# A change to a kernel

A Trainium2 kernel in raw Bass. Each change is traced through the code before it is run; then its result is given, and at the end why.

## The inputs

From the reference program:

~~~python
D_MODEL = 2048
BATCH = 1
SEQ = 256
DEPTH = 2
GRID_W = 64
CTX_LEN = 256
N_MIXERS = 2
MIXER_MLA = 0
MIXER_FOURIER = 1
N_MLA_LAYERS = (DEPTH + 1) // 2
N_FNO_LAYERS = DEPTH // 2
N_HEADS = 16
Q_LORA = 512
KV_LORA = 512
QK_NOPE = 128
QK_ROPE = 64
V_DIM = 128
ROPE_BASE = 10000.0
Q_BLOCK = 128
SM_SCALE = (QK_NOPE + QK_ROPE) ** -0.5
FNO_GROUPS = 8
FNO_GROUP_DIM = D_MODEL // FNO_GROUPS
D_FF = 5632
CONV_W = 3
NORM_EPS = 1e-6
N_MOD = 6
kernel_name = "hybrid_mla_fnet_convffn_dit"
_drawn_inputs = setup_inputs
def setup_inputs(seed: int = 0) -> dict:
    key = jax.random.key(seed)
    ks = jax.random.split(key, 20)
    nrm = jax.random.normal
    f32 = jnp.float32
    D = D_MODEL
    return {
        "x": nrm(ks[0], (BATCH, SEQ, D), f32),
        "c": nrm(ks[1], (BATCH, D), f32),
        "ctx": nrm(ks[2], (BATCH, CTX_LEN, D), f32),
        "c_ctx": nrm(ks[3], (D,), f32),
        "ada_w": nrm(ks[4], (DEPTH, D, N_MOD * D), f32) * D ** -0.5,
        "ada_b": nrm(ks[5], (DEPTH, N_MOD * D), f32) * 0.02,
        "norm1_g": 1.0 + 0.02 * nrm(ks[6], (DEPTH, D), f32),
        "norm2_g": 1.0 + 0.02 * nrm(ks[7], (DEPTH, D), f32),
        "mla_w_dqkv": nrm(ks[8], (N_MLA_LAYERS, D, Q_LORA + KV_LORA + QK_ROPE), f32) * D ** -0.5,
        "mla_q_norm_g": 1.0 + 0.02 * nrm(ks[9], (N_MLA_LAYERS, Q_LORA), f32),
        "mla_kv_norm_g": 1.0 + 0.02 * nrm(ks[10], (N_MLA_LAYERS, KV_LORA), f32),
        "mla_w_uq": nrm(ks[11], (N_MLA_LAYERS, Q_LORA, N_HEADS * (QK_NOPE + QK_ROPE)), f32) * Q_LORA ** -0.5,
        "mla_w_ukv": nrm(ks[12], (N_MLA_LAYERS, KV_LORA, N_HEADS * (QK_NOPE + V_DIM)), f32) * KV_LORA ** -0.5,
        "mla_w_o": nrm(ks[13], (N_MLA_LAYERS, N_HEADS * V_DIM, D), f32) * (N_HEADS * V_DIM) ** -0.5,
        "fno_w": nrm(ks[14], (N_FNO_LAYERS, D, D), f32) * D ** -0.5,
        "ffn_w_up": nrm(ks[15], (DEPTH, D, 2 * D_FF), f32) * D ** -0.5,
        "ffn_conv_w": nrm(ks[16], (DEPTH, CONV_W, 2 * D_FF), f32) * CONV_W ** -0.5,
        "ffn_conv_b": nrm(ks[17], (DEPTH, 2 * D_FF), f32) * 0.02,
        "ffn_w_down": nrm(ks[18], (DEPTH, D_FF, D), f32) * D_FF ** -0.5,
        "final_norm_g": 1.0 + 0.02 * nrm(ks[19], (D,), f32),
    }
def setup_inputs(seed=0):
    import zlib
    import numpy as np
    out = dict(_drawn_inputs(seed))
    spreads = {}
    factors = {'norm1_g': 6.941,
     'norm2_g': 2.841,
     'mla_q_norm_g': 8.0,
     'mla_kv_norm_g': 8.0,
     'ffn_conv_b': 3.589,
     'final_norm_g': 2.922}
    for name, (base, spread) in spreads.items():
        noise = np.random.default_rng([zlib.crc32(name.encode()), seed]).standard_normal(out[name].shape)
        drawn = base * np.exp(spread * noise) if base else spread * noise
        out[name] = __import__('jax').numpy.asarray(drawn.astype(out[name].dtype))
    for name, factor in factors.items():
        out[name] = (out[name] * factor).astype(out[name].dtype)
    return out
~~~

## The kernel

This version passes the check below. Parts that the changes do not touch are left out, as marked.

~~~python
from contextlib import ExitStack
import numpy as np
import concourse.bass as bass
from concourse import mybir
P = 128
D = 2048
KT = D // P
SEQ = 256
NTOK = 2 * SEQ
HEADS = 16
LORA = 512
LT = LORA // P
ROPE = 64
VD = 128
SM_SCALE = (128 + ROPE) ** -0.5
EPS = 1e-6
# ... lines 17 to 21 left out
RING = 4
# ... lines 23 to 30 left out
QUARTERS = 4
# ... lines 32 to 34 left out
C_KR = 4 * QUARTERS
C_HEAD = C_KR + 2
N_HEAD = 2 * HEADS
C_WO = C_HEAD + N_HEAD
# ... lines 39 to 50 left out
def backbone(nc, xT, ctxT, cond, ada_late, ada_b, gains, lat_gains, early_w, weights, conv, consts, rope,
# ... lines 52 to 55 left out
    with es:
        base = -(-nc.sbuf_base // 64) * 64
        room = nc.sbuf_usable_end - base
        es.enter_context(nc.sbuf_tensor("arena", [P, (room - 64) // 4], f32))
# ... lines 60 to 82 left out
        sq = place("sq", [P, NTOK])
# ... lines 84 to 163 left out
        bank = [es.enter_context(nc.psum_tensor(f"bank{i}", [P, 512], f32)) for i in range(8)]
        sem = lambda name: es.enter_context(nc.semaphore(name))
        raw_in = [sem(f"raw_in{s}") for s in range(RING)]
        ada_in = [sem(f"ada_in{s}") for s in range(ARING)]
        early_in = [sem(f"early_in{s}") for s in range(EARLY_RING)]
        x_in, ctx_in = [[sem(f"{n}_in{r}") for r in range(4)] for n in ("x", "ctx")]
        cond_in, const_in, small_in, conv_in, dft_in = (
            sem(n) for n in ("cond_in", "const_in", "small_in", "conv_in", "dft_in"))
        stored = sem("stored")
        hi_done, lo_done, chunk_used = sem("hi_done"), sem("lo_done"), sem("chunk_used")
        silu_c_done, silu_zero, silu_ready, ada_used, early_used = (
            sem("silu_c_done"), sem("silu_zero"), sem("silu_ready"), sem("ada_used"), sem("early_used"))
        rows_out, rows_turned = sem("rows_out"), sem("rows_turned")
        ada_rows, ada_turned = sem("ada_rows"), sem("ada_turned")
        acc_cleared, ada_summed, mod_done, scl_done = (
            sem("acc_cleared"), sem("ada_summed"), sem("mod_done"), sem("scl_done"))
        sq_done, sqt_done, norm_summed, var_done, std_done, rstd_done = (
            sem(n) for n in ("sq_done", "sqt_done", "norm_summed", "var_done", "std_done", "rstd_done"))
        sq0_done, lat_sq, lat_done, xr_done = sem("sq0_done"), sem("lat_sq"), sem("lat_done"), sem("xr_done")
        pre_done, h_hi_done, h_ready = sem("pre_done"), sem("h_hi_done"), sem("h_ready")
        lat_pre, lat_hi, lat_ready = sem("lat_pre"), sem("lat_hi"), sem("lat_ready")
        kr_taken, kr_rot, kr_step, kr_hi_done, kr_ready, kr_zero = (
            sem("kr_taken"), sem("kr_rot"), sem("kr_step"), sem("kr_hi_done"), sem("kr_ready"), sem("kr_zero"))
        tile_done, tile_taken, y_done, y_free = sem("tile_done"), sem("tile_taken"), sem("y_done"), sem("y_free")
        v_done, v_hi_done, v_taken, kn_done, kn_hi_done, kn_taken, qn_hi_done, qn_taken = (
            sem(n) for n in ("v_done", "v_hi_done", "v_taken", "kn_done", "kn_hi_done", "kn_taken", "qn_hi_done",
                             "qn_taken"))
        rq_taken, cos_done, rot_done, sin_done, rope_done, qr_hi_done, qr_ready = (
            sem(n) for n in ("rq_taken", "cos_done", "rot_done", "sin_done", "rope_done", "qr_hi_done", "qr_ready"))
        s_done, negmax_done, exp_done, rinv_done, diag_done = (
            sem(n) for n in ("s_done", "negmax_done", "exp_done", "rinv_done", "diag_done"))
        t_done, pt_hi_done, pt_ready, o_done, o_hi_done, o_taken = (
            sem(n) for n in ("t_done", "pt_hi_done", "pt_ready", "o_done", "o_hi_done", "o_taken"))
        mid_done, left_done, silu_done, gated, a_hi_done, a_ready = (
            sem(n) for n in ("mid_done", "left_done", "silu_done", "gated", "a_hi_done", "a_ready"))
        dft_hi_done, dft_ready, ab_done, ab_hi_done, ab_ready, f_hi_done = (
            sem(n) for n in ("dft_hi_done", "dft_ready", "ab_done", "ab_hi_done", "ab_ready", "f_hi_done"))
        T_UP0, T_DFT = 4, 4 + 2 * FT
        T_UP1 = T_DFT + KT
        Y_WO, Y_FFN0 = 0, KT
        Y_FNO, Y_FFN1 = Y_FFN0 + 2 * KT, Y_FFN0 + 3 * KT
        NRM_KV, NRM_Q, NRM_L0F, NRM_L1, NRM_L1F, NRM_OUT = 2, 3, 4, 5, 6, 7
        H_L0F, H_L1, H_L1F, H_OUT = 32, 48, 64, 80
        SQ_ADDS = KT - 1
        FOURIER_AT = (5, 9, 13)
        PART_ADA = (0, 1, 4, 5)
        MOD_G2 = (MODS_EARLY + 4, MODS_EARLY + 8)
        def one(ap):
            return ap.rearrange("p o n -> p (o n)")
        def row(t, i):
# ... lines 214 to 220 left out
        def head_chunk(n):
            return C_HEAD + 3 + 2 * n
        def value_chunk(j):
            return head_chunk(2 * j - 2) + 1 if j else C_HEAD
        def rope_chunk(j):
            return head_chunk(2 * j - 1) if j else C_HEAD + 1
        def kq_chunk(m):
            return head_chunk(m - 1) + (m - 1) % 2 if m else C_HEAD + 2
# ... lines 229 to 231 left out
        def _(sp):
# ... lines 233 to 237 left out
            def follow_split(c, slot):
                if isinstance(c, int) and c + RING >= N_CHUNKS:
                    return
                sp.wait_ge(lo_done, c + 1)
# ... lines 242 to 271 left out
            follow_split(C_KR - RING, 0)
            follow_split(C_KR - RING + 1, 1)
# ... lines 274 to 276 left out
            for c in range(C_KR - RING + 2, C_HEAD + 7):
# ... lines 278 to 299 left out
            def ffn(c0, layer):
# ... lines 301 to 327 left out
                if layer == 0:
                    sp.wait_ge(chunk_used, c2)
# ... lines 330 to 347 left out
        def _(pool):
            def residual_squares(round_, after):
# ... lines 350 to 352 left out
                pool.tensor_copy(sq[:, 0:SEQ], sqt[:, 0, :]).then_inc(sq_done, 1)
                for m in range(1, KT - 1):
                    pool.wait_ge(sqt_done, t0 + m + 1)
                    pool.wait_ge(sq_done, a0 + m)
                    pool.tensor_tensor(sq[:, 0:SEQ], sq[:, 0:SEQ], sqt[:, m % 2, :], ALU.add).then_inc(sq_done, 1)
            residual_squares(0, (o_taken, 1 + HEADS))
            residual_squares(1, (norm_summed, NRM_L0F + 1))
            residual_squares(2, (norm_summed, NRM_L1 + 1))
            residual_squares(3, (norm_summed, NRM_L1F + 1))
        @block.scalar
        def _(act):
            def split(c, rounds):
                slot = rounds % RING
                act.wait_ge(raw_in[slot], 4 * (c - slot) + 16)
                if not (isinstance(c, int) and c < RING):
                    act.wait_ge(chunk_used, c - RING + 1)
                act.copy(w_hi[:, slot, :], raw[:, slot, :]).then_inc(hi_done, 1)
# ... lines 370 to 374 left out
            def std(k, cols):
                act.wait_ge(var_done, k)
                act.activation(rstd[:, 0:cols], rstd[:, 0:cols], ACT.Sqrt).then_inc(std_done, 1)
# ... lines 378 to 405 left out
                    split(4 * g + 1, 4 * g + 1)
                first_ready(g)
                for j in range(4):
                    first_hi(g, j)
                if g == QUARTERS - 1:
                    split(4 * g, 4 * g)
                    split(4 * g + 1, 4 * g + 1)
                split(4 * g + 2, 4 * g + 2)
                split(4 * g + 3, 4 * g + 3)
                for j in range(4, 2 * QK):
                    first_hi(g, j)
            def cq_square(t):
                act.wait_ge(chunk_used, C_KR - 2 + 2 * (t // 2))
                act.activation(cq_sq[:, t, :], cq_bank(t), ACT.Square).then_inc(lat_sq, 1)
            for t in range(LT):
                act.wait_ge(lat_done, t + 1)
                act.activation(acc0[:, t * NTOK:(t + 1) * NTOK], bank[t][:, :], ACT.Square).then_inc(lat_sq, 1)
            split(C_KR, C_KR)
            split(C_KR + 1, C_KR + 1)
            for t in range(LT):
                cq_square(t)
# ... lines 427 to 437 stand in the diff
                act.wait_ge(lat_pre, LT + m + 1)
                act.copy(cq_hi[:, m, :], cq[:, m, :]).then_inc(lat_hi, 1)
            def keys_turned():
                act.wait_ge(kr_step, 3)
                act.copy(kr_hi[0:ROPE, 0, :], kro[0:ROPE, :]).then_inc(kr_hi_done, 1)
                act.copy(kr_hi[ROPE:P, 1, :], kro[ROPE:P, :]).then_inc(kr_hi_done, 1)
            def v_high(j, e):
                act.wait_ge(*((chunk_used, value_chunk(j) + 1) if e else (v_done, j + 1)))
                act.copy(v_hi[:, j % 2, 2 * e:2 * e + 2, :], bank[B_V[e]][:, :].rearrange("p (t n) -> p t n", t=2))\
                    .then_inc(v_hi_done, 1)
            def keys_high(m):
                act.wait_ge(kn_done, m + 1)
                act.copy(kn_hi[:, m % 2, :], bank[B_K][:, :]).then_inc(kn_hi_done, 1)
            def queries_high(m):
                act.wait_ge(chunk_used, kq_chunk(m) + 1)
                act.mul(qn_hi[:, m % 2, :], bank[B_Q][:, 0:SEQ], SM_SCALE).then_inc(qn_hi_done, 1)
            def rope_take(j):
                act.wait_ge(chunk_used, rope_chunk(j) + 1)
                act.copy(qraw[:, :], bank[B_R][:, 0:SEQ]).then_inc(rq_taken, 1)
            def rope_high(j):
                act.wait_ge(rope_done, j + 1)
                act.copy(qr_hi[:, j % 2, :], tq[:, :]).then_inc(qr_hi_done, 1)
            def exps(n):
                for qt in range(2):
                    act.wait_ge(negmax_done, 2 * n + qt + 1)
                    act.activation(prob[:, qt, :], bank[4 + qt][:, :], ACT.Exp, bias=negmax[:, qt:qt + 1],
                                   accum_out=psum_row[:, qt:qt + 1]).then_inc(exp_done, 1)
            def diagonals(n):
                act.wait_ge(rinv_done, n + 1)
                for qt in range(2):
                    act.mul(diag[:, qt, :], ident, rinv[:, qt:qt + 1]).then_inc(diag_done, 1)
            def probs_high(n):
                for qt in range(2):
                    act.wait_ge(t_done, 2 * n + qt + 1)
                    act.copy(pt_hi[:, :, qt * P:(qt + 1) * P], bank[6 + qt][:, :].rearrange("p (t n) -> p t n", t=4))\
                        .then_inc(pt_hi_done, 1)
            def out_high(n):
                act.wait_ge(o_done, n + 1)
                act.copy(row(h_hi, n), bank[3][:, 0:SEQ]).then_inc(o_hi_done, 1)
            def head_split(c):
                if c <= C_WO + 3:
                    split(c, c)
            def ada_rows_out(b):
                act.wait_ge(ada_summed, b + 1)
                for n in range(ADA_BLOCKS[b][1]):
# ... lines 483 to 494 stand in the diff
            for n in range(HEADS):
                c, more, j = head_chunk(n), n + 1 < HEADS, n // 2 + 1
                diagonals(n)
                if n % 2 and more:
                    rope_take(j)
                if n:
                    out_high(n - 1)
                if n == HEADS // 2:
                    ada_rows_out(0)
                if n % 2:
                    head_split(c + 4)
                if more:
                    keys_high(n + 1)
                if n % 2 and more:
                    rope_high(j)
                if more:
                    queries_high(n + 1)
                if n % 2 == 0:
                    head_split(c + 4)
                probs_high(n)
# ... lines 515 to 522 left out
            def load_sqrt():
                act.activation(warm[:, :], ones[:, 0:1], ACT.Sqrt)
# ... lines 525 to 551 left out
            def ffn(c0, T0, P0, Y0, layer, after):
                def pair(c, T, Pn, f, j, s):
                    split(c + 4, c0)
                    split(c + 5, c0 + 1)
                    for g in range(2):
                        act.wait_ge(chunk_used, c + 2 * g + 2)
# ... lines 558 to 586 left out
                for c in range(c3 + 4, c3 + 28):
                    if c < N_CHUNKS:
                        split(c, c)
                    if 2 * (c - c3 - 4) >= 3 * (m + 1):
                        residual_square(Y0 + KT, 2 * layer + 1, (norm_summed, after), m)
                        m += 1
                for m in range(m, KT):
                    residual_square(Y0 + KT, 2 * layer + 1, (norm_summed, after), m)
# ... lines 595 to 616 left out
            square(C_FNO, Y_FNO, 2, (norm_summed, NRM_L1 + 1))
# ... lines 618 to 621 left out
        def _(dve):
            def split(c, slot):
                dve.wait_ge(hi_done, c + 1)
                dve.tensor_tensor(w_lo[:, slot, :], raw[:, slot, :], w_hi[:, slot, :].bitcast(f32), ALU.subtract)\
                    .then_inc(lo_done, 1)
# ... lines 627 to 634 left out
            def ada_step(b, k, e, a):
# ... lines 636 to 638 left out
                if isinstance(a, int) and a in (ADA_AT[B_DQKV], ADA_AT[B_HEADS]):
                    dve.tensor_scalar(acc[:, :], ada[:, slot, :], col, None, ALU.mult).then_inc(ada_used, 1)
                    return
                dve.wait_ge(ada_used, a - width + 1)
                dve.scalar_tensor_tensor(acc[:, :], ada[:, slot, :], col, acc[:, :], ALU.mult, ALU.add)\
                    .then_inc(ada_used, 1)
            def mods(b):
                first, n = ADA_BLOCKS[b]
                dve.wait_ge(ada_turned, b + 1)
                for i in range(n):
                    out, bias = [m[:, first + i, :].rearrange("p (q t) -> p t q", t=4) for m in (mod, bias_s)]
                    op = dve.tensor_tensor(out, bank[7][:, i * KT:(i + 1) * KT].rearrange("p (t q) -> p t q", t=4), bias,
                                           ALU.add)
                op.then_inc(mod_done, 1)
            def scales(i, scale, gain, need):
                dve.wait_ge(mod_done, need)
                dve.scalar_tensor_tensor(scl[:, i, :], scale, 1.0, gain_s[:, gain, :], ALU.add, ALU.mult)\
                    .then_inc(scl_done, 1)
            def invert(k, cols):
                dve.wait_ge(std_done, k)
# ... lines 659 to 668 left out
            def variance(cols, n):
                dve.tensor_scalar(rstd[:, 0:cols], bank[6][:, 0:cols], 1.0 / n, EPS, ALU.mult, ALU.add)\
                    .then_inc(var_done, 1)
            def first_mods(g):
# ... lines 673 to 675 left out
                dve.tensor_tensor(mod_c[:, :, ks], first[:, :, ks, 1], bias_s[:, 0:2, ks], ALU.add).then_inc(mod_done, 1)
                dve.tensor_tensor(mod[:, 0:2, ks], first[:, :, ks, 0], bias_s[:, 0:2, ks], ALU.add).then_inc(mod_done, 1)
                for i, md in ((1, mod_c), (0, mod)):
                    dve.wait_ge(mod_done, 2 * g + 2 - i)
                    dve.scalar_tensor_tensor(scl[:, i, ks], md[:, SC1, ks], 1.0, gain_s[:, 0, ks], ALU.add, ALU.mult)\
                        .then_inc(scl_done, 1)
                dve.wait_ge(scl_done, 2 * g + 2)
            def normalised(g, j):
                k, context = tile_of(g, j)
                dst, src, cols = (ctx_s, ctx_s, slice(0, SEQ)) if context else (h_pre, x, slice(SEQ, NTOK))
                dve.tensor_tensor(dst[:, k, :], src[:, k, :], rstd[:, cols], ALU.mult).then_inc(xr_done, 1)
            def first_lo(g, j):
                k, context = tile_of(g, j)
                dst, src, hi_part = (hc_lo, ctx_s, hc_hi) if context else (h_lo, h_pre, h_hi)
                dve.wait_ge(pre_done, 2 * QK * g + j + 1)
                lo_of(dst[:, k, :], src[:, k, :], hi_part[:, k, :], h_ready)
            def kr_take():
                dve.wait_ge(chunk_used, C_HEAD)
                dve.tensor_copy(kro[:, :], bank[7][:, :]).then_inc(kr_taken, 1)
            def kr_turn():
                dve.wait_ge(kr_rot, 1)
                dve.tensor_tensor(krt[:, :], bank[7][:, 0:SEQ], sin, ALU.mult).then_inc(kr_step, 1)
                dve.tensor_tensor(kro[:, SEQ:NTOK], kro[:, SEQ:NTOK], cos, ALU.mult).then_inc(kr_step, 1)
                dve.wait_ge(kr_step, 2)
                dve.tensor_tensor(kro[:, SEQ:NTOK], kro[:, SEQ:NTOK], krt[:, :], ALU.add).then_inc(kr_step, 1)
            def kr_low():
                dve.wait_ge(kr_hi_done, 1)
                lo_of(kr_lo[0:ROPE, 0, :], kro[0:ROPE, :], kr_hi[0:ROPE, 0, :], kr_ready)
                dve.wait_ge(kr_hi_done, 2)
# ... lines 705 to 710 stand in the diff
            dve.wait_ge(norm_summed, 2)
            variance(NTOK, D)
            invert(1, NTOK)
            for g in range(QUARTERS):
                for j in range(2 * QK):
                    normalised(g, j)
            dve.wait_ge(small_in, 16 * 4)
            for g in range(QUARTERS):
                first_mods(g)
                if g < QUARTERS - 1:
                    split(4 * g, 0)
                    split(4 * g + 1, 1)
                for j in range(4):
                    first_lo(g, j)
                if g == QUARTERS - 1:
                    split(4 * g, 0)
                    split(4 * g + 1, 1)
                split(4 * g + 2, 2)
                split(4 * g + 3, 3)
                for j in range(4, 2 * QK):
                    first_lo(g, j)
            split(C_KR, C_KR % RING)
            split(C_KR + 1, (C_KR + 1) % RING)
            dve.wait_ge(norm_summed, NRM_KV + 1)
            variance(NTOK, LORA)
            split(C_HEAD, C_HEAD % RING)
            kv_normalise()
            split(C_HEAD + 1, (C_HEAD + 1) % RING)
# ... lines 739 to 755 stand in the diff
            def v_low(j, e):
                dve.wait_ge(v_hi_done, 2 * j + e + 1)
                lo_of(v_lo[:, j % 2, 2 * e:2 * e + 2, :], bank[B_V[e]][:, :].rearrange("p (t n) -> p t n", t=2),
                      v_hi[:, j % 2, 2 * e:2 * e + 2, :], v_taken)
            def keys_low(m):
                dve.wait_ge(kn_hi_done, m + 1)
                lo_of(kn_lo[:, m % 2, :], bank[B_K][:, :], kn_hi[:, m % 2, :], kn_taken)
            def queries_low(m):
                dve.wait_ge(qn_hi_done, m + 1)
                dve.scalar_tensor_tensor(qn_lo[:, m % 2, :], bank[B_Q][:, 0:SEQ], SM_SCALE,
                                         qn_hi[:, m % 2, :].bitcast(f32), ALU.mult, ALU.subtract).then_inc(qn_taken, 1)
            def rope_cos(j):
                dve.wait_ge(rq_taken, j + 1)
                dve.scalar_tensor_tensor(tq[:, :], qraw[:, :], SM_SCALE, cos, ALU.mult, ALU.mult).then_inc(cos_done, 1)
            def rope_sin(j):
                dve.wait_ge(rot_done, j + 1)
                dve.wait_ge(cos_done, j + 1)
                dve.scalar_tensor_tensor(qraw[:, :], bank[B_R][:, 0:SEQ], SM_SCALE, sin, ALU.mult, ALU.mult)\
                    .then_inc(sin_done, 1)
                dve.wait_ge(sin_done, j + 1)
                dve.tensor_tensor(tq[:, :], tq[:, :], qraw[:, :], ALU.add).then_inc(rope_done, 1)
            def rope_low(j):
                dve.wait_ge(qr_hi_done, j + 1)
                lo_of(qr_lo[:, j % 2, :], tq[:, :], qr_hi[:, j % 2, :], qr_ready)
            def maximum(n, qt):
                dve.wait_ge(s_done, 2 * n + qt + 1)
                dve.reduce_max(negmax[:, qt:qt + 1], bank[4 + qt][:, :], axis=AX.X, negate=True).then_inc(negmax_done, 1)
            def inverse(n):
                dve.wait_ge(exp_done, 2 * n + 2)
                dve.reciprocal(rinv[:, :], psum_row[:, :]).then_inc(rinv_done, 1)
            def probs_low(n, qt):
                dve.wait_ge(pt_hi_done, 2 * n + qt + 1)
                lo_of(pt_lo[:, :, qt * P:(qt + 1) * P], bank[6 + qt][:, :].rearrange("p (t n) -> p t n", t=4),
                      pt_hi[:, :, qt * P:(qt + 1) * P], pt_ready)
            def out_low(n):
                dve.wait_ge(o_hi_done, n + 1)
                lo_of(row(h_lo, n), bank[3][:, 0:SEQ], row(h_hi, n), o_taken)
            def head_split(c):
                if c <= C_WO + 3:
                    split(c, c % RING)
# ... lines 796 to 810 stand in the diff
            maximum(0, 1)
            for n in range(HEADS):
                c, more, j, a = head_chunk(n), n + 1 < HEADS, n // 2 + 1, 4 * (n // 2)
                inverse(n)
                if n % 2 == 0:
                    if n == HEADS // 2:
                        dve.wait_ge(ada_summed, 1)
                    head_ada(a)
                    if n:
                        out_low(n - 1)
                    if more:
                        keys_low(n + 1)
                    if n == HEADS // 2:
                        mods(0)
                    if more:
                        queries_low(n + 1)
                    head_ada(a + 1)
                    probs_low(n, 0)
                    probs_low(n, 1)
                    head_split(c + 4)
                    if n + 2 < HEADS:
# ... lines 832 to 840 left out
                else:
                    head_ada(a + 3)
                    out_low(n - 1)
                    if more:
                        rope_cos(j)
                    head_split(c + 4)
                    if more:
                        keys_low(n + 1)
                        rope_sin(j)
                        queries_low(n + 1)
                        rope_low(j)
# ... lines 852 to 862 left out
            def residual(m, e, gate, *after):
# ... lines 864 to 866 left out
                dve.scalar_tensor_tensor(xm, bank[4 + e][:, 0:SEQ], g, xm, ALU.mult, ALU.add).then_inc(y_free, 1)
            def square(c0, b, gate):
                with dve.Fori(0, KT // 2) as i:
                    for t in range(2):
# ... lines 871 to 873 left out
                        residual(m, t, gate, chunk_used, c + 2)
                        split(c + 5, (c0 + 2 * t + 1) % RING)
            def norm(k, n_sum):
                dve.wait_ge(norm_summed, n_sum + 1)
                dve.tensor_scalar(rstd[:, 0:SEQ], bank[6][:, 0:SEQ], 1.0 / D, EPS, ALU.mult, ALU.add)\
                    .then_inc(var_done, 1)
                invert(k, SEQ)
            def normed(k, n_sum, h0, i, shift, results=None, between=None):
# ... lines 882 to 884 left out
                for m in range(KT + 2):
                    if m < KT:
                        dve.scalar_tensor_tensor(h_pre[:, m, :], x[:, m, :], scl[:, i, m:m + 1], rstd[:, 0:SEQ],
                                                 ALU.mult, ALU.mult).then_inc(pre_done, 1)
                    if m >= 2:
                        j = m - 2
                        dve.wait_ge(h_hi_done, h0 + j + 1)
                        dve.scalar_tensor_tensor(h_lo[:, j, :], h_pre[:, j, :], mod[:, shift, j:j + 1],
                                                 h_hi[:, j, :].bitcast(f32), ALU.add, ALU.subtract).then_inc(h_ready, 1)
                    if between:
                        between(m)
            def ffn(c0, T0, P0, layer):
                dve.wait_ge(conv_in, 16 * (layer + 1))
                def pair(c, Pn, f, j, s):
                    split(c + 4, c0 % RING)
                    split(c + 5, (c0 + 1) % RING)
                    for g in range(2):
# ... lines 902 to 904 left out
                        dve.scalar_tensor_tensor(v[:, 1:SEQ], b[:, 0:SEQ - 1], t[:, :, 0], v[:, 1:SEQ],
                                                 ALU.mult, ALU.add).then_inc(left_done, 1)
                        dve.wait_ge(left_done, 2 * Pn + g + 1)
                        dve.scalar_tensor_tensor(v[:, 0:SEQ - 1], b[:, 1:SEQ], t[:, :, 2], v[:, 0:SEQ - 1],
                                                 ALU.mult, ALU.add).then_inc(tile_taken, 1)
                        split(c + 6 + g, (c0 + 2 + g) % RING)
                    dve.wait_ge(silu_done, Pn + 1)
                    dve.tensor_tensor(ga[:, :], cv[:, s, 0, :], cv[:, s, 1, :], ALU.mult).then_inc(gated, 1)
# ... lines 913 to 937 left out
                def down(i, t, results=None):
# ... lines 939 to 947 left out
                    residual(m, t, gate, chunk_used, c1 + 4 * m + 4)
# ... lines 949 to 963 left out
                for t in range(8):
# ... lines 965 to 974 left out
                    for e in range(3):
                        if e:
                            residual(2 * t + e - 1, e - 1, gate,
                                     *((chunk_used, c3 + 3 * t + 3) if e == 2 else (y_done, 8 * layer + t + 1)))
# ... lines 979 to 1020 left out
            for m in range(KT):
                dve.scalar_tensor_tensor(h_pre[:, m, :], x[:, m, :], gain_s[:, 4, m:m + 1], rstd[:, 0:SEQ],
                                         ALU.mult, ALU.mult).then_inc(pre_done, 1)
        @block.tensor
        def _(pe):
# ... lines 1026 to 1035 left out
            def residual_sum(round_):
                pe.wait_ge(sq_done, SQ_ADDS * (round_ + 1))
                pe.matmul(bank[6][:, 0:SEQ], ones, sq[:, 0:SEQ], start=True, stop=False)
                pe.wait_ge(sqt_done, KT * (round_ + 1))
                pe.matmul(bank[6][:, 0:SEQ], ones, sqt[:, 1, :], start=False, stop=True)\
                    .then_inc(norm_summed, 1)
# ... lines 1042 to 1045 left out
            def lat_sum(squares, cols, need):
# ... lines 1047 to 1049 left out
                mm.then_inc(norm_summed, 1)
# ... lines 1051 to 1068 left out
            def turn(g):
                if g == 0:
                    pe.wait_ge(small_in, 16 * 4)
                    pe.wait_ge(var_done, 1)
# ... lines 1073 to 1078 left out
            def first_sums(n, r):
# ... lines 1080 to 1084 left out
                if r == 3:
                    mm.then_inc(norm_summed, 1)
# ... lines 1087 to 1108 left out
            def latent_unit(g, u):
                kk, half = u // 2, u % 2
                if u < 2:
                    pe.wait_ge(lo_done, 4 * g + 2 * u + 2)
                if half == 0:
                    pe.wait_ge(h_ready, 2 * (QK * g + kk + 1))
                for t in (2 * half, 2 * half + 1):
                    latent_kv(g, t, kk)
                for t in (2 * half, 2 * half + 1):
                    mm = latent_cq(g, t, kk)
                if kk == QK - 1:
                    mm.then_inc(chunk_used, 2)
            def latent_last():
                g = QUARTERS - 1
                for kk in range(QK):
                    pe.wait_ge(h_ready, 2 * (QK * g + kk + 1))
                    for t in range(LT):
                        if kk == 0 and t % 2 == 0:
                            pe.wait_ge(lo_done, 4 * g + 1 + t)
                        mm = latent_kv(g, t, kk)
                        if kk == QK - 1:
                            mm.then_inc(lat_done, 1)
                for t in range(LT):
                    if t % 2 == 0:
                        pe.wait_ge(lo_done, 4 * g + 2 + t)
                    for kk in range(QK):
# ... lines 1135 to 1145 stand in the diff
            pe.wait_ge(const_in, 16)
            pe.wait_ge(silu_ready, 1)
            for i in range(8):
                first_sums(i // 4, i % 4)
            for a in range(0, N_EARLY, 2):
                g, k = a // KT, a % KT
                early_pair(a)
                if g and k == 2:
                    turn(g - 1)
                if g and 6 <= k < 14:
                    units = {6: (0,), 8: (1, 2), 10: (3, 4), 12: (5,)}[k]
                    if g < QUARTERS - 1 and k == 12:
                        units = (5, 6, 7)
                    for u in units:
                        latent_unit(g - 1, u)
            turn(QUARTERS - 1)
            latent_unit(QUARTERS - 2, 6)
# ... lines 1163 to 1171 stand in the diff
                pe.wait_ge(lo_done, c + 1)
                if j:
                    pe.wait_ge(*((kn_taken, 2 * j) if e else (sin_done, j)))
                for t in range(2):
                    tok = slice((2 * e + t) * P, (2 * e + t + 1) * P)
                    for k in range(LT):
                        w = slice(2 * k * UNIT, 2 * (k + 1) * UNIT)
                        mm = moving(bank[B_V[e]][:, t * 2 * VD:(t + 1) * 2 * VD], ckv_hi[:, k, tok],
                                    ckv_lo[:, k, tok], w_hi[:, c % RING, w], w_lo[:, c % RING, w], k == 0, k == LT - 1)
                mm.then_inc(chunk_used if e else v_done, 1)
            def keys(m):
                c = kq_chunk(m)
                pe.wait_ge(lo_done, c + 1)
                pe.wait_ge(*((kn_taken, m) if m % 2 else (v_taken, m + 2)))
                for k in range(LT):
                    mm = product(bank[B_K][:, :], c % RING, k, ckv_hi[:, k, :], ckv_lo[:, k, :], k == 0, k == LT - 1)
                mm.then_inc(kn_done, 1)
            def queries(m):
                c = kq_chunk(m)
                if m:
                    pe.wait_ge(qn_taken, m)
                for k in range(LT):
                    mm = product(bank[B_Q][:, 0:SEQ], c % RING, 4 + k, cq_hi[:, k, :], cq_lo[:, k, :], k == 0, k == LT - 1)
                mm.then_inc(chunk_used, 1)
            def rope_queries(j):
                c = rope_chunk(j)
                pe.wait_ge(lo_done, c + 1)
                pe.wait_ge(v_taken, 2 * j + 1)
                for k in range(LT):
                    mm = product(bank[B_R][:, 0:SEQ], c % RING, k, cq_hi[:, k, :], cq_lo[:, k, :], k == 0, k == LT - 1)
                mm.then_inc(chunk_used, 1)
            def rotate(j):
                pe.wait_ge(rq_taken, j + 1)
                pe.matmul(bank[B_R][:, 0:SEQ], rot, qraw[:, :], start=True, stop=True).then_inc(rot_done, 1)
            def scores(m):
                buf, pair = m % 2, (m // 2) % 2
                pe.wait_ge(kn_taken, m + 1)
                pe.wait_ge(qn_taken, m + 1)
                if m % 2 == 0:
                    pe.wait_ge(qr_ready, m // 2 + 1)
                for qt in range(2):
                    rows = slice(qt * P, (qt + 1) * P)
                    out = bank[4 + qt][:, :]
                    q_hi, q_lo = qn_hi[:, buf, rows], qn_lo[:, buf, rows]
                    r_hi, r_lo = qr_hi[:, pair, rows], qr_lo[:, pair, rows]
                    pe.matmul(out, q_lo, kn_hi[:, buf, :], start=True, stop=False)
                    pe.matmul(out, q_hi, kn_lo[:, buf, :], start=False, stop=False)
                    pe.matmul(out, r_lo, kr_hi[:, buf, :], start=False, stop=False)
                    pe.matmul(out, r_hi, kr_lo[:, buf, :], start=False, stop=False)
                    pe.matmul(out, r_hi, kr_hi[:, buf, :], start=False, stop=False)
                    pe.matmul(out, q_hi, kn_hi[:, buf, :], start=False, stop=True).then_inc(s_done, 1)
            def transposes(n):
                for qt in range(2):
                    pe.wait_ge(diag_done, 2 * n + qt + 1)
                    for t in range(4):
                        mm = pe.matmul(bank[6 + qt][:, t * P:(t + 1) * P], prob[:, qt, t * P:(t + 1) * P],
                                       diag[:, qt, :], start=True, stop=True)
                    mm.then_inc(t_done, 1)
            def outputs(n):
                pe.wait_ge(pt_ready, 2 * n + 2)
                pe.wait_ge(o_taken, n + 1)
                pair, v = (n // 2) % 2, slice((n % 2) * VD, (n % 2 + 1) * VD)
                for t in range(4):
                    mm = moving(bank[3][:, 0:SEQ], v_hi[:, pair, t, v], v_lo[:, pair, t, v], pt_hi[:, t, :],
                                pt_lo[:, t, :], t == 0, t == 3)
                mm.then_inc(o_done, 1)
            pe.wait_ge(lat_ready, LT)
            values(0, 0)
            turn_keys()
# ... lines 1241 to 1249 stand in the diff
            for n in range(HEADS):
                j, more = n // 2 + 1, n + 1 < HEADS
                if n == HEADS // 2:
                    acc_rows(0)
                if n % 2 and more:
                    rope_queries(j)
                if more:
                    keys(n + 1)
                if n == HEADS // 2:
                    acc_turn(0)
                if n % 2 and more:
                    rotate(j)
                if more:
                    queries(n + 1)
                if n == HEADS // 2:
                    pe.wait_ge(mod_done, MODS_EARLY + 1)
                transposes(n)
                if n % 2 == 0 and n + 2 < HEADS:
                    values(j, 0)
                    values(j, 1)
# ... lines 1270 to 1273 left out
            def square(c0, Y0, hh, hl):
                with pe.Fori(0, KT // 2) as i:
                    for t in range(2):
                        pe.wait_ge(y_free, Y0 + 2 * i + t + 1)
                        for k in range(KT):
                            e = 2 * t + k // 8
                            if k % 8 == 0:
                                pe.wait_ge(lo_done, c0 + 4 * i + e + 1)
                            mm = product(bank[4 + t][:, 0:SEQ], (c0 + e) % RING, k % 8, hh[:, k, :], hl[:, k, :],
                                         k == 0, k == KT - 1)
                            if k % 8 == 7:
                                mm.then_inc(chunk_used, 1)
            def up(c0, T0, i, h0=None, turned=None):
                if h0 is not None:
                    pe.wait_ge(lo_done, c0 + 4)
                    for k in range(KT):
                        pe.wait_ge(h_ready, h0 + k + 1)
                        for g in range(2):
                            mm = product(bank[(T0 + g) % 4][:, 0:SEQ], (c0 + 2 * g + k // 8) % RING, k % 8,
                                         h_hi[:, k, :], h_lo[:, k, :], k == 0, k == KT - 1)
                            if k % 8 == 7 and g == 0:
                                mm.then_inc(chunk_used, 1)
                    mm.then_inc(chunk_used, 2)
                for g in range(0 if h0 is None else 2, 4):
                    pe.wait_ge(tile_taken, T0 + 4 * i + g - 3)
                    for k in range(KT):
                        e = 2 * g + k // 8
                        if k % 8 == 0:
                            pe.wait_ge(lo_done, c0 + 8 * i + e + 1)
                        mm = product(bank[(T0 + g) % 4][:, 0:SEQ], (c0 + e) % RING, k % 8, h_hi[:, k, :],
                                     h_lo[:, k, :], k == 0, k == KT - 1)
                        if k % 8 == 7:
                            mm.then_inc(chunk_used, 1)
                    if turned is not None and g == 0:
                        acc_turn(turned)
            def ffn(c0, T0, P0, Y0, h0, layer):
# ... lines 1310 to 1316 left out
                def down(i, t):
                    pe.wait_ge(y_free, Y0 + 2 * i + t + 1)
                    for k in range(PARTS[0]):
                        e = 4 * t + k // 8
                        if k % 8 == 0:
                            pe.wait_ge(lo_done, c1 + 8 * i + e + 1)
# ... lines 1323 to 1325 left out
                        if k % 8 == 7:
                            mm.then_inc(chunk_used, 1)
# ... lines 1328 to 1343 left out
                for t in range(KT):
                    pe.wait_ge(y_free, Y0 + KT + t + 1)
                    for k in range(PARTS[1]):
                        u = PARTS[1] * t + k
                        c = c3 + u // 8
                        if u % 8 == 0:
                            pe.wait_ge(lo_done, c + 1)
# ... lines 1351 to 1354 left out
                        if u % 8 == 7:
                            mm.then_inc(chunk_used, 1)
# ... lines 1357 to 1405 left out
def weight_stream(w_dqkv, w_uq, w_ukv, w_o, fno_w, w_up, w_down):
# ... lines 1407 to 1411 left out
    w_cq = tile_blocks(w_dqkv[:, :LORA])
    w_ckv = tile_blocks(w_dqkv[:, LORA:2 * LORA])
    w_kr = np.concatenate([w_dqkv[:, 2 * LORA:]] * 2, 1)
# ... lines 1415 to 1419 left out
    q = w_uq.reshape(LORA, HEADS, P + ROPE)
    kv = w_ukv.reshape(LORA, HEADS, P + VD)
# ... lines 1422 to 1426 left out
    def rope_q(p):
        w = np.zeros((8, P, P), np.float32)
        w[:LT] = tile_blocks(q[:, 2 * p:2 * p + 2, P:].reshape(LORA, P))[0]
# ... lines 1430 to 1455 left out
def constants():
    ident_ones = np.stack([np.eye(P), np.ones((P, P))], 1).astype(np.float32)
    half = ROPE // 2
    inv = np.power(np.float32(10000.0), -np.arange(0, half, 2, dtype=np.float32) / np.float32(half))
# ... lines 1460 to 1465 left out
    for b in range(0, P, half):
        for j in range(half // 2):
            turn[b + half // 2 + j, b + j] = -1.0
            turn[b + j, b + half // 2 + j] = 1.0
# ... lines 1470 to 1523 left out
~~~

## The check

Each version is built for the chip and then run in the instruction-level simulator with its race detector on. The run must end, and the outputs must be finite and agree with the reference within bounds. A version can fail by a data race, a semaphore race, a deadlock, NaN or inf, wrong values, a read of memory that it has not written, or a refusal by the build. The simulator fills memory that was never written with NaN and refuses most reads of bytes that still belong to an earlier tile. The race detector takes semaphore waits and drains, with what follows from them, as order. Queue order serves between TensorE's matmuls and transposes, except in the row-tile case below; on another engine it does not order a compute instruction's write after an earlier compute instruction's read, whatever the distance. It also counts as data races, when nothing orders them, two engines on one PSUM bank and 32-partition quadrant, reads included; two matmuls from different row tiles of one tiling mode into one bank and quadrant; and two Pool instructions in which different Q7 cores both read or both write the same 16 partitions, the cores being counted from each operand's start partition. A wait on an engine's compute instruction covers its earlier compute instructions. Most reads of SBUF or PSUM bytes last written under another tensor's name are refused, padding included.

## Change 1, to the kernel above

~~~diff
--- before.py
+++ after.py
@@ -427,11 +427,11 @@
             split(C_HEAD, C_HEAD)
             std(2, NTOK)
             split(C_HEAD + 1, C_HEAD + 1)
+            act.wait_ge(var_done, 3)
+            act.activation(sq[:, 0:SEQ], sq[:, 0:SEQ], ACT.Sqrt).then_inc(std_done, 1)
             for m in range(LT):
                 act.wait_ge(lat_pre, m + 1)
                 act.copy(ckv_hi[:, m, :], ckv[:, m, :]).then_inc(lat_hi, 1)
-            act.wait_ge(var_done, 3)
-            act.activation(sq[:, 0:SEQ], sq[:, 0:SEQ], ACT.Sqrt).then_inc(std_done, 1)
             split(C_HEAD + 2, C_HEAD + 2)
             split(C_HEAD + 3, C_HEAD + 3)
             for m in range(LT):
@@ -483,12 +483,12 @@
                     act.copy(ada_row[:, n, :], bank[7 - n][:, :]).then_inc(ada_rows, 1)
             v_high(0, 0)
             v_high(0, 1)
+            rope_take(0)
             keys_turned()
-            rope_take(0)
+            queries_high(0)
+            rope_high(0)
+            split(C_HEAD + 4, C_HEAD + 4)
             keys_high(0)
-            split(C_HEAD + 4, C_HEAD + 4)
-            rope_high(0)
-            queries_high(0)
             split(C_HEAD + 5, C_HEAD + 5)
             split(C_HEAD + 6, C_HEAD + 6)
             exps(0)
@@ -705,6 +705,9 @@
                 lo_of(kr_lo[ROPE:P, 1, :], kro[ROPE:P, :], kr_hi[ROPE:P, 1, :], kr_ready)
             def kv_normalise():
                 invert(2, NTOK)
+                dve.wait_ge(norm_summed, NRM_Q + 1)
+                dve.tensor_scalar(sq[:, 0:SEQ], bank[6][:, 0:SEQ], 1.0 / LORA, EPS, ALU.mult, ALU.add)\
+                    .then_inc(var_done, 1)
                 for m in range(LT):
                     dve.scalar_tensor_tensor(ckv[:, m, :], bank[m][:, :], lgain_s[:, 1, m:m + 1], rstd[:, :],
                                              ALU.mult, ALU.mult).then_inc(lat_pre, 1)
@@ -739,17 +742,13 @@
             for m in range(LT):
                 dve.wait_ge(lat_hi, m + 1)
                 lo_of(ckv_lo[:, m, :], ckv[:, m, :], ckv_hi[:, m, :], lat_ready)
-            dve.wait_ge(norm_summed, NRM_Q + 1)
-            dve.tensor_scalar(sq[:, 0:SEQ], bank[6][:, 0:SEQ], 1.0 / LORA, EPS, ALU.mult, ALU.add).then_inc(var_done, 1)
-            kr_take()
             dve.wait_ge(std_done, 3)
             dve.reciprocal(sq[:, 0:SEQ], sq[:, 0:SEQ]).then_inc(rstd_done, 1)
-            split(C_HEAD + 2, (C_HEAD + 2) % RING)
             dve.wait_ge(rstd_done, 3)
             for m in range(LT):
                 dve.scalar_tensor_tensor(cq[:, m, :], cq_bank(m), lgain_s[:, 0, m:m + 1], sq[:, 0:SEQ],
                                          ALU.mult, ALU.mult).then_inc(lat_pre, 1)
-            split(C_HEAD + 3, (C_HEAD + 3) % RING)
+            kr_take()
             for m in range(LT):
                 dve.wait_ge(lat_hi, LT + m + 1)
                 lo_of(cq_lo[:, m, :], cq[:, m, :], cq_hi[:, m, :], lat_ready)
@@ -796,15 +795,17 @@
             def head_ada(a):
                 ada_step(a // KT, a % KT, a % ARING, a)
             v_low(0, 0)
+            split(C_HEAD + 2, (C_HEAD + 2) % RING)
             kr_turn()
             v_low(0, 1)
+            rope_cos(0)
             kr_low()
-            rope_cos(0)
+            queries_low(0)
+            rope_sin(0)
+            rope_low(0)
+            split(C_HEAD + 3, (C_HEAD + 3) % RING)
             keys_low(0)
             split(C_HEAD + 4, (C_HEAD + 4) % RING)
-            rope_sin(0)
-            rope_low(0)
-            queries_low(0)
             split(C_HEAD + 5, (C_HEAD + 5) % RING)
             split(C_HEAD + 6, (C_HEAD + 6) % RING)
             maximum(0, 0)
@@ -1135,11 +1136,12 @@
                         mm = latent_cq(g, t, kk)
                     if t % 2:
                         mm.then_inc(chunk_used, 2)
-            def rope_keys(c, half):
+            def rope_keys(c, half, u0=0, u1=8):
                 pe.wait_ge(lo_done, c + 1)
-                for u in range(8):
+                for u in range(u0, u1):
                     mm = both_streams(bank[7][:, :], c % RING, u, 8 * half + u)
-                mm.then_inc(chunk_used, 1)
+                if u1 == 8:
+                    mm.then_inc(chunk_used, 1)
             def turn_keys():
                 pe.wait_ge(kr_taken, 1)
                 pe.matmul(bank[7][:, 0:SEQ], rot, kro[:, SEQ:NTOK], start=True, stop=True).then_inc(kr_rot, 1)
@@ -1163,9 +1165,10 @@
             latent_unit(QUARTERS - 2, 7)
             latent_last()
             lat_sum(acc0[:, :].rearrange("p (t n) -> p t n", t=LT), NTOK, LT)
-            rope_keys(C_KR, 0)
+            rope_keys(C_KR, 0, 0, 2)
             pe.wait_ge(var_done, 2)
             lat_sum(cq_sq, SEQ, 2 * LT)
+            rope_keys(C_KR, 0, 2, 8)
             rope_keys(C_KR + 1, 1)
             def values(j, e):
                 c = value_chunk(j)
@@ -1241,9 +1244,9 @@
             values(0, 1)
             pe.wait_ge(lat_ready, 2 * LT)
             rope_queries(0)
+            queries(0)
+            rotate(0)
             keys(0)
-            rotate(0)
-            queries(0)
             pe.wait_ge(kr_ready, 2)
             pe.wait_ge(kr_zero, 4)
             scores(0)
~~~

### Trace

1. The hunks, in the diff's order.
   - ScalarE, latent part: the Sqrt on `sq[:, 0:SEQ]` (waits `var_done` 3, raises `std_done`) moves ahead of the four `ckv_hi` copies.
   - ScalarE, head prologue: `rope_take(0)` moves before `keys_turned()`. `queries_high(0)`, `rope_high(0)` and `split(C_HEAD + 4)` now precede `keys_high(0)`.
   - VectorE `kv_normalise`: gains the wait on `norm_summed` for `NRM_Q + 1` and the variance from bank 6 into `sq`.
   - VectorE, latent part: loses that variance and the splits of `C_HEAD + 2` and `C_HEAD + 3`. `kr_take()` moves behind the `cq` writes.
   - VectorE, head prologue: `split(C_HEAD + 2)` now follows `v_low(0, 0)`. The query work precedes `split(C_HEAD + 3)` and `keys_low(0)`.
   - TensorE `rope_keys`: takes a range of units and raises `chunk_used` only if `u1 == 8`.
   - TensorE: the first key chunk is cut at unit 2, with `lat_sum(cq_sq, ...)` in between.
   - TensorE, head prologue: `queries(0)`, `rotate(0)`, `keys(0)` replaces `keys(0)`, `rotate(0)`, `queries(0)`.

2. Numbers. `C_KR` = 16, `C_HEAD` = 18, `RING` = 4. Chunk 18 sits in slot 2 (values), 19 in slot 3 (rope queries), 20 in slot 0 (keys and queries of head 0), 21 in slot 1, 22 in slot 2, 23 in slot 3 and 24 in slot 0.

3. Does moving the variance and Sqrt earlier close a cycle? VectorE in `kv_normalise` passes `invert(2, NTOK)` and then waits `norm_summed` 4. TensorE reaches the `cq_sq` sum after `rope_keys(16, 0, 0, 2)`, which needs `lo_done` 17, and after `var_done` 2. VectorE runs `split(C_KR, ...)` and `variance(NTOK, LORA)` before `kv_normalise`. The `cq_sq` sum is called with need 8. ScalarE issues all eight squares before it reaches `std(2, NTOK)`, and `cq_square` needs `chunk_used` 14 and 16, both raised in `latent_last`. ScalarE then waits `var_done` 3, which needs none of its later copies. No cycle forms.

4. Is bank 6 safe, and `sq`? The first variance reads bank 6 and raises `var_done` 2. TensorE waits for that before the `cq_sq` sum writes there, and the second variance waits `norm_summed` 4. On `sq`, the Sqrt waits `var_done` 3, the reciprocal waits `std_done` 3, and the `cq` products wait `rstd_done` 3. The in-place chain is ordered link by link.

5. Does the cut of `rope_keys` keep the counts? Units 0 to 1 come first without an increment, then 2 to 7 with one, so `chunk_used` is 17 after chunk 16 and 18 after chunk 17. `kr_take` waits 18 and so sees a complete bank 7. The accumulation flags of `both_streams` are on left-out lines, but its arguments `u` and `8 * half + u` are the same values in the same order. The intervening sum writes bank 6, not bank 7.

6. Do the ring refills still run? ScalarE's `split(20)` needs `chunk_used` 17 and `split(21)` needs 18; both come from the key chunks. `split(22)` needs 19, from `values(0, 1)`. `split(24)` needs 21, and that count now arrives with `queries(0)`, before `keys(0)` has read slot 0. Can ScalarE overwrite `w_hi` slot 0 too early? `keys_high(0)` stands before `split(C_HEAD + 6)` and executes `act.wait_ge(kn_done, m + 1)`. That wait is met only by the completed `keys(0)`. VectorE's half of `split(24)` waits `hi_done` 25, behind it. This suspicion closes.

7. Now the weights that `queries(0)` reads. For `m` = 0, `c = kq_chunk(0)` = 20 and `product(bank[B_Q][:, 0:SEQ], c % RING, 4 + k, ...)` uses slot 0. The function's only wait is `if m: pe.wait_ge(qn_taken, m)`, which is skipped. It has no `lo_done` wait; that wait stands in `keys(m)`: `pe.wait_ge(lo_done, c + 1)`, i.e. 21. The old order ran `keys(0)` first, so it covered `queries(0)`. Now it comes afterwards.

8. Does any earlier TensorE wait cover chunk 20?
   - `values(0, 0)` and `values(0, 1)` wait `lo_done` 19.
   - `rope_queries(0)` waits `lo_done` 20, which only covers chunk 19.
   - `pe.wait_ge(lat_ready, 2 * LT)` waits 8, raised by the last `cq_lo` write. In the old VectorE order `split(C_HEAD + 2, ...)` preceded that write; now the split is after it.
   - `rope_queries(0)` also waits `v_taken` 1, raised by `v_low(0, 0)`. The new split is the next VectorE call after `v_low(0, 0)`, so it is not covered.
   - `turn_keys` waits `kr_taken` 1, older still.

   None follows the `w_lo` write of chunk 20.

9. Is the high half covered? ScalarE issues `split(C_HEAD + 2, C_HEAD + 2)` before the `cq_hi` copies. `lat_ready` 8 follows `lat_hi` 8, so `w_hi` slot 0 is ordered. Only `w_lo` is exposed. VectorE's `dve.tensor_tensor(w_lo[:, slot, :], raw[:, slot, :], w_hi[:, slot, :].bitcast(f32), ALU.subtract)` writes all of slot 0, while `queries(0)` may read its units 4 to 7.

10. Could another edge arise in between? From `rope_queries(0)` to `queries(0)` TensorE executes no wait. `rotate(0)` waits `rq_taken`, but after `queries(0)`. In the reverse direction, `split(20)` waits only `hi_done` 21, so the write is not ordered after the read either. The engines are independent processors, and the Trainium skill's architecture overview names unsynchronized access to the same memory as a hazard. The work of `rope_queries(0)` may give the split time to finish, but duration is not an ordering edge. If the read comes first, it finds the low halves of chunk 16, which are written bytes and not NaN.

11. Remaining places, for a hang. TensorE's `rope_queries(0)` feeds `rope_take(0)`, then `rope_cos(0)`. `kr_turn` has `kr_rot` from `turn_keys`, and `keys_turned` gets `kr_step` 3. `queries(0)` raises `chunk_used` 21 for `queries_high(0)`. `rotate(0)` needs `rq_taken` 1 and feeds `rope_sin(0)`, then `rope_high(0)`. `keys(0)` needs `lo_done` 21 and `v_taken` 2, both raised before VectorE waits on anything from `keys(0)`. The prologue drains without a cycle.

12. Weighing. The latent reordering, the bank 6 and `sq` chains and the slot reuse all close. What remains is the `w_lo` slot 0 write of chunk 20 by VectorE against the read by `queries(0)`, with no semaphore path either way, on every schedule. Wrong values are only possible and depend on timing; the missing order does not. The forecast is a data race in SBUF on `w_lo`.

Verdict before the run: it fails with a data race (chance of passing: 4 in 100).

### Result

The version failed with a data race.

~~~text
RaceCondition: Single-core race (core 0)
READ(w_lo_56) without proper synchronization with prior op WRITE(w_lo_56) which is DVE instruction #133, but this READ is only synchronized with DVE instructions through #132.
Prior Instruction I-3895 : DVE TensorTensor wait:S[hi_done]>=21 out=[dt.float32r@w_lo_56_set:[[4096, 128], [1, 1024]]] in=[dt.float32@raw_53_set:[[4096, 128], [1, 1024]], dt.float32@w_hi_55_set:[[4096, 128], [1, 1024]]] op=AluOpType.subtract  update:S[lo_done]++1
Current Instruction I-7188 :  PE Matmult out=[dt.float32@bank1_set:[[512, 128], [1, 256]]] in=[dt.float32r@cq_hi_80_set:[[1024, 128], [1, 256]], dt.float32r@w_lo_56_set+512:[[4096, 128], [1, 128]]] start_tensor_calc=False stop_tensor_calc=False tile_size=(128, 128) tile_position=(0, 0) 
~~~

## Trying a fix

Steps 7 to 9 found it. DVE instruction #133, waiting `hi_done` 21, is `split(C_HEAD + 2)`, chunk 20. The PE read into bank1 is `queries(0)`; offset 512, four 128-wide units, is unit 4 of slot 0. `queries` must wait for its own chunk's `lo_done`.

~~~diff
--- before.py
+++ after.py
@@ -1194,4 +1194,5 @@
                 if m:
                     pe.wait_ge(qn_taken, m)
+                pe.wait_ge(lo_done, c + 1)
                 for k in range(LT):
                     mm = product(bank[B_Q][:, 0:SEQ], c % RING, 4 + k, cq_hi[:, k, :], cq_lo[:, k, :], k == 0, k == LT - 1)
~~~

`queries(0)` now waits `lo_done` 21, which orders the whole `w_lo` write before its reads. VectorE reaches that split after `v_low(0, 0)`, and nothing before it needs `queries(0)`, so no cycle forms. In the head loop `keys` has already waited for the same count. Slot 0 stays guarded by `keys_high(0)` before chunk 24. A second hidden race among the reordered latent or prologue lines is the remaining risk. Chance of passing: 91 in 100.

The patched version passed the check.

The run confirms that the added `lo_done` wait closes the race and that the reordered prologue ends with agreeing outputs in the simulator; the patched version was not run on a chip. The patch cures the fault and keeps the whole change. It gives up only the start of `queries(0)` before its low split. For later heads the wait repeats the one in `keys`. The printed lines show no other place that needs mending.

## Why change 1 failed

The rule is the check's: semaphore waits and drains, with what follows from them, count as order. Before the change `queries(0)` had borrowed protections, among them the wait in `keys(0)` and the split's place ahead of the `cq_lo` writes; the change removed both. A chip can be harmed: the Trainium skill's architecture overview calls unsynced concurrent access to the same memory a real hazard. An early read would take chunk 16's low halves (not run).

The trace in hindsight. The forecast was right. Steps 7 and 8 decided it and hold. The result agrees with step 9, since the reported operand is `w_lo`; that `w_hi` is ordered follows from the code, not from the message. Step 6's closure holds by the code: `keys_high(0)` waits `kn_done` 1 before ScalarE's `split(C_HEAD + 6, ...)`. Step 5 left the flags of `both_streams` to left-out lines and said so. The first run stopped at the race and left step 11's no-hang finding unproved; the patched version ran to its end and so bears that finding out with the wait added.

To carry over. When two TensorE calls that read the same ring slot are swapped, check that the call now first still runs behind a wait that follows the write of all it reads there. That wait may be its own or an earlier one in the TensorE queue, and one that covered it by accident is lost when the writer moves behind the event waited for.
